# Trunk with mixer layers, dense FFN and top-two eight-expert MoE FFN

A Trainium2 kernel in Tile, and a series of changes to it. Each change is traced through the code, then its result is given.

The kernel keeps 256 tokens of width 1024 in `xs` and runs mixer layers, a dense FFN and a mixture of eight experts over them, streaming weight blocks through `raw`, `wh` and `wl` tiles as a high and a low part. In `moe`, one-hot matrices gather each expert's tokens into 128 slots; `gate_up` and `down` form the products on TensorE, and `scatter` or `scatters` adds them back into `xs`. Where `light[:, e]` is 1, the upper 64 slots carry the low parts of the lower 64, so that the third product is issued only under `tc.If(cnt[e] > 64)`. Inside `tc.manual_schedule` most work beside the weight products is placed by piece number: `on` puts it before a piece and `pe_on` behind one. Tile supplies the semaphores and hands out the slots of each tag, among them the shared `t2` scratch tiles and four PSUM banks each for "mm" and "dn".

## The inputs

The reference program's inputs, by name, type and shape:

~~~text
x: float32 [1, 256, 1024]
norm1_g: float32 [2, 1024]
w_in: float32 [2, 1024, 2048]
pool_w: float32 [2, 4, 64, 64]
pool_scale: float32 [2, 256]
sgu_ln_g: float32 [2, 512]
sgu_ln_b: float32 [2, 512]
sgu_w: float32 [2, 4, 128, 128]
sgu_b: float32 [2, 4, 128]
conv_w: float32 [2, 3, 256]
group_g: float32 [2, 1024]
w_out: float32 [2, 1024, 1024]
norm2_g: float32 [2, 1024]
ffn_w_gate: float32 [1, 1024, 3584]
ffn_w_up: float32 [1, 1024, 3584]
ffn_w_down: float32 [1, 3584, 1024]
router_w: float32 [1, 1024, 8]
router_b: float32 [1, 8]
moe_w_gate: float32 [1, 8, 1024, 3584]
moe_w_up: float32 [1, 8, 1024, 3584]
moe_w_down: float32 [1, 8, 3584, 1024]
final_g: float32 [1024]
~~~

## The kernel

This version passes the check below. Parts that the changes do not touch are left out, as marked.

~~~python
from contextlib import ExitStack
import concourse.bass as bass
import concourse.tile as tile
from concourse import mybir
from concourse._compat import with_exitstack
F32 = mybir.dt.float32
F32R = mybir.dt.float32r
BF16 = mybir.dt.bfloat16
I32 = mybir.dt.int32
AF = mybir.ActivationFunctionType
ALU = mybir.AluOpType
AX = mybir.AxisListType
PSUM = bass.MemoryType.PSUM
P = 128
D = 1024
T = 256
NB = T // P
KD = D // P
FF = 3584
NPAN = FF // 512
NE = 8
EPS = 1e-6
PAD = 16
OFF = 1000.0
NEG = -3.0e38
C_PS, C_CW, C_GA, C_GC, C_SB, C_RW = 0, 4, 16, 20, 24, 32
C_N1, C_N2 = 96, 112
C_WS = 128
N_PAR = C_WS + 2 * 4 * P
K_ID, K_IO, K_TRI, K_T8, K_SW, K_RC = 0, P, 2 * P, 3 * P, 3 * P + 64, 4 * P + 64
N_CON = K_RC
@with_exitstack
def trunk_kernel(ctx, tc, x, rows, rows_s, params, consts, pool_w, rb,
                 w_in, w_out, w_gate, w_up, w_down, m_gate, m_up, m_down, out):
    nc = tc.nc
    NRAW, NWC, NWH = 7, 5, 8
    cst = ctx.enter_context(tc.tile_pool(name="cst", bufs=1))
    wp = ctx.enter_context(tc.tile_pool(name="wp", bufs=2))
    sb = ctx.enter_context(tc.tile_pool(name="sb", bufs=2))
    mxs = ExitStack()
    mx = mxs.enter_context(tc.tile_pool(name="mx", bufs=1))
    ps = ctx.enter_context(tc.tile_pool(name="ps", bufs=4, space=PSUM))
    def bank(tag, name):
        return ps.tile([P, 512], F32, tag=tag, name=name)
    order = []
    def add_mixer(l):
        order.extend(w_in[l * 8 + i] for i in range(8))
        order.extend(w_out[l * 4 + i] for i in (1, 2, 0, 3))
# ... lines 49 to 65 left out
    def add_ffn(steps, g, u, d):
        for kind, e, n in steps:
            src = {"G": g, "U": u, "D": d}[kind]
            order.extend(src[(e * NPAN + n) * 2 + i] for i in range(2))
# ... lines 70 to 75 left out
    NW = len(order)
    extra = []
    HALF = (0, 2 * NW - 1)
    raws, conv, pos, slots = {}, {}, [0, 0, 0], {}
    def raw_tag(i):
        if extra:
            j = i - extra[1]
            if j < 2:
                return "xo", 2
            if (j - 2) % (NRAW + 1) == 0 and i < NW - 30:
                return "rx", 1
        return "raw", NRAW
    def w_dma(j, between=None):
        while pos[0] < min(j, NW):
# ... lines 90 to 96 left out
            t = pool.tile([P, 2048], F32, tag=tag, name=f"raw{i}", bufs=bufs)
# ... lines 98 to 105 left out
    def w_conv(j, eng=None):
        while pos[1] < min(j, 2 * NW):
# ... lines 108 to 110 left out
            h = wp.tile([P, 1024], F32R, tag="wh", name=f"wh{i}", bufs=NWH)
            lo = wp.tile([P, 1024], F32R, tag="wl", name=f"wl{i}", bufs=NWC)
# ... lines 113 to 123 left out
    def piece(k, hold=False):
        i = pos[2]
        pos[2] += 1
        w_dma(NW)
        if hold:
            assert i < pos[1]
        else:
            w_conv(i + NWC)
        h, lo = conv.pop(i)
        return (h.rearrange("p (k n) -> p k n", k=k), lo.rearrange("p (k n) -> p k n", k=k))
    def group(k, n):
        first = pos[2]
        w_conv(first + NWC)
        return [piece(k, True) for _ in range(n)]
    def release(chain, n=NWC):
        with ExitStack() as st:
            for ins in chain:
                st.enter_context(tc.issue_after(ins.ins))
            w_conv(min(pos[2] + NWC, pos[1] + n))
    def mm3(o, xh, xl, wh, wl, start, stop):
        nc.tensor.matmul(o, xh, wh, start=start, stop=False)
        nc.tensor.matmul(o, xl, wh, start=False, stop=False)
        nc.tensor.matmul(o, xh, wl, start=False, stop=stop)
    xs = cst.tile([P, NB, D], F32, name="xs")
    con = cst.tile([P, N_CON], F32, name="con")
    par = cst.tile([P, C_WS], F32, name="par")
    rcnt = mx.tile([P, 2, T], F32, name="rcnt")
    wsT = mx.tile([P, 2, 4, P], F32, name="wsT")
# ... lines 152 to 161 left out
    def load_rows(l, eng):
        lnr = mx.tile([P, D], F32, tag="lnr", name=f"lnr{l}")
        eng.dma_start(lnr, rows[l].partition_broadcast(P))
        gbr = mx.tile([P, 512], F32, tag="gbr", name=f"gbr{l}")
        eng.dma_start(gbr, rows_s[l].partition_broadcast(P))
        return lnr, gbr
    mix_rows = [load_rows(0, nc.sync)]
    ident = con[:, K_ID:K_ID + P]
    iotam = con[:, K_IO:K_IO + P]
    swap = con[:, K_SW:K_SW + P]
    tri8 = con[:, K_T8:K_T8 + 64].rearrange("p (j i) -> p j i", j=8)
    ones = mx.tile([P, P], F32, name="ones")
    nc.vector.memset(ones, 1.0)
    mhalf = cst.tile([P, 2], F32, name="mhalf")
    nc.vector.memset(mhalf, -0.5)
    nc.scalar.copy(mhalf[:, 1:2], mhalf[:, 0:1])
    ones_b = cst.tile([P, P], BF16, name="ones_b")
    nc.vector.memset(ones_b, 1.0)
    tri_b = cst.tile([P, P], BF16, name="tri_b")
    rwg = cst.tile([P, KD, NE], F32, name="rwg")
    def load_rest():
        nc.vector.tensor_copy(tri_b, con[:, K_TRI:K_TRI + P])
        nc.gpsimd.memset(wsT[64:, :, :, :64], 0.0)
        nc.vector.tensor_tensor(scg, par[:, C_PS:C_PS + 4], par[:, C_GA:C_GA + 4], op=ALU.mult)
        nc.vector.tensor_tensor(rwg, par[:, C_RW:C_RW + 64].rearrange("p (k e) -> p k e", k=KD),
                                par[:, C_N2 + 8:C_N2 + 16].unsqueeze(2).to_broadcast([P, KD, NE]), op=ALU.mult)
    pwbd = mx.tile([P, 2, 2, P], F32, name="pwbd")
    nc.gpsimd.memset(pwbd, 0.0)
# ... lines 190 to 193 left out
    rb_t = cst.tile([P, NE], F32, name="rb_t")
    nc.gpsimd.dma_start(rb_t, rb.partition_broadcast(P))
    scg = cst.tile([P, 4], F32, name="scg")
    apad = mx.tile([P, 2, PAD + T], F32, name="apad")
    nc.gpsimd.memset(apad[:, :, :PAD], 0.0)
    s_t = mx.tile([P, 2, PAD + T], F32, name="s_t")
    nc.gpsimd.memset(s_t[:, :, :PAD], 0.0)
    t_t = mx.tile([P, 2, PAD + T], F32, name="t_t")
    nc.gpsimd.memset(t_t[:, :, :PAD], 0.0)
    def col(name):
        return sb.tile([P, 1], F32, tag="col", name=name, bufs=24)
    def t2(name, dt=F32):
        return sb.tile([P, 512], dt, tag="t2", name=name, bufs=9)
    def rstd_of(ms, name, ins=False):
        r = col(name)
        i = nc.gpsimd.tensor_tensor(r, ms, mhalf[:, :1], op=ALU.pow)
        return (r, i) if ins else r
    last_junk = []
    def stats(b, nm, ins=False):
        junk = t2(f"junk{nm}{b}", BF16)
        last_junk[:] = [junk]
        ss = [col(f"ss{nm}{b}{i}") for i in range(2)]
        for i in range(2):
            q = slice(i * 512, (i + 1) * 512)
            nc.scalar.activation(junk, xs[:, b, q], AF.Square, scale=1.0 / 32.0, accum_out=ss[i])
        tot = col(f"tot{nm}{b}")
        nc.vector.scalar_tensor_tensor(tot, ss[0], EPS, ss[1], op0=ALU.add, op1=ALU.add)
        if ins:
            return (tot, *rstd_of(tot, f"rs{nm}{b}", True))
        return tot, rstd_of(tot, f"rs{nm}{b}")
    def transpose4(src, i, nm, tag="mm"):
        pt = bank(tag, f"tr{nm}")
        for c in range(4):
            nc.tensor.transpose(pt[:, c * P:(c + 1) * P], src[:, (i * 4 + c) * P:(i * 4 + c + 1) * P], ident)
        return pt
    def split(hi, lo, pt):
        return (nc.scalar.copy(hi, pt),
                nc.vector.tensor_tensor(lo, pt, hi.bitcast(F32), op=ALU.subtract))
    def big(name, dt=F32R):
        return sb.tile([P, KD, T], dt, tag="big", name=name, bufs=4)
    def scaled_T(b, nm, c0, hT, lT):
        pts = [transpose4(xs[:, b], i, f"{nm}{b}{i}").rearrange("p (c t) -> p c t", c=4) for i in range(2)]
        xg = []
        for i in range(2):
            g = par[:, c0 + i * 4:c0 + i * 4 + 4].unsqueeze(2).to_broadcast([P, 4, P])
            t = t2(f"xg{nm}{b}{i}").rearrange("p (c t) -> p c t", c=4)
            nc.vector.tensor_tensor(t, pts[i], g, op=ALU.mult)
            xg.append(t)
        for i in range(2):
            q = (slice(None), slice(i * 4, i * 4 + 4), slice(b * P, (b + 1) * P))
            ch = split(hT[q], lT[q], xg[i])
        return ch
    def token_products(acc, hT, lT, groups, between=None):
        k0 = 0
        for gi, n in enumerate(groups):
# ... lines 249 to 258 left out
    def channel_products(acc, hT, lT):
        for c in range(2):
            wh, wl = piece(8)
            o = acc[:, c * T:(c + 1) * T]
            for k in range(KD):
                nc.tensor.matmul(o, wh[:, k], hT[:, k], start=k == 0, stop=False)
                nc.tensor.matmul(o, wh[:, k], lT[:, k], start=False, stop=False)
                nc.tensor.matmul(o, wl[:, k], hT[:, k], start=False, stop=k == KD - 1)
        return acc
    def rms_row(rss, nm, tag):
        rr = mx.tile([P, 2, T], F32, tag="rr", name=f"rr{nm}")
        prr = bank(tag, f"prr{nm}")
        for b in range(NB):
            dg = t2(f"dg{nm}{b}")[:, :P]
            nc.vector.tensor_scalar(dg, ident, rss[b], None, op0=ALU.mult)
            nc.tensor.matmul(prr[:, b * P:(b + 1) * P], ones, dg, start=True, stop=True)
        nc.scalar.copy(rr[:, 0], prr[:, :T])
        nc.scalar.activation(rr[:, 1], prr[:, :T], AF.Square)
        return rr
    def mixer(l, hT, lT, tots, rss, after):
        def token_panel(nm, tag):
            acc = [bank(tag, f"{nm}{l}{b}") for b in range(NB)]
            token_products(acc, hT, lT, (3, 1) if nm == "v" else (1, 1, 1, 1))
            return acc
        def channel_panel(nm, tag="mm"):
            return channel_products(bank(tag, f"{nm}{l}"), hT, lT).rearrange("p (c t) -> p c t", c=2)
# ... lines 285 to 291 left out
        for b in range(NB):
            st = sb.tile([P, 8], F32, tag="st", name=f"st{l}{b}")
            nc.vector.bn_stats(st[:, :6], pv[b])
            mv = sb.tile([P, 2], F32, tag="mv", name=f"mv{l}{b}")
# ... lines 296 to 337 left out
        def sh(t, n):
            return slice(PAD - n, PAD + T - n)
# ... lines 340 to 348 left out
        def group_rstd(sq, nm):
            res = []
            pss = bank("mm", f"ssq{nm}{l}")
            for b in range(NB):
                for c in range(2):
                    nc.tensor.matmul(pss[:, b * P:(b + 1) * P], sq[:, c, b * P:(b + 1) * P], ones,
                                     start=c == 0, stop=c == 1)
            for b in range(NB):
                ms = col(f"ms{nm}{l}{b}")
                nc.vector.tensor_scalar(ms, pss[:, b * P:b * P + 1], 1.0 / 256.0, EPS, op0=ALU.mult, op1=ALU.add)
                res.append(rstd_of(ms, f"r{nm}{l}{b}"))
            return res
# ... lines 361 to 383 left out
            def cw(j):
                i = C_CW + l * 6 + j * 2 + c
                return par[:, i:i + 1]
# ... lines 387 to 400 left out
        def project(acc, b, k, w, first, last):
            wh, wl = w
            tk = slice(b * P, (b + 1) * P)
            for n in range(2):
                q = slice(n * 512, (n + 1) * 512)
                mm3(acc[b][n], yT[:, k, tk], yTl[:, k, tk], wh[:, 0, q], wl[:, 0, q], first, last)
        def project_out(acc, b, r):
            for n in range(2):
                q = slice(n * 512, (n + 1) * 512)
                nc.vector.scalar_tensor_tensor(xs[:, b, q], acc[b][n], r[b], xs[:, b, q], op0=ALU.mult, op1=ALU.add)
        def accs(tag, nm):
            return [[bank(tag, f"o{nm}{l}{b}{n}") for n in range(2)] for b in range(NB)]
# ... lines 413 to 425 left out
        if l == 1:
            mxs.close()
            extra[:] = [ctx.enter_context(tc.tile_pool(name="wx", bufs=1)), pos[0]]
# ... lines 429 to 444 left out
    def dense_ffn(hT, lT, rss, after):
        gact, hTs, acc = {}, {}, {}
        rB = None
        def v(t):
            return t.rearrange("p (c t) -> p c t", c=2)
        for kind, e, n in dense_steps:
# ... lines 451 to 467 left out
            elif kind == "U":
                for i in range(2):
                    pp = channel_products(bank("mm", f"U{n}{i}"), hT, lT)
                    if n == 0:
                        pt = bank("mm", f"gT{i}")
                        for b in range(NB):
                            for c in range(2):
                                nc.tensor.transpose(pt[:, c * T + b * P:c * T + (b + 1) * P],
                                                    gs[b][:, (i * 2 + c) * P:(i * 2 + c + 1) * P], ident)
                        gt = t2(f"sgT{i}")
                        nc.vector.tensor_tensor(v(gt), v(pt), rB, op=ALU.mult)
                    else:
                        gt = gact.pop((n, i))
                        nc.gpsimd.tensor_tensor(v(gt), v(gt), rB, op=ALU.mult)
                    nc.vector.tensor_tensor(gt, gt, pp, op=ALU.mult)
                    hh, hl = t2(f"hh{n}{i}", F32R), t2(f"hl{n}{i}", F32R)
                    split(hh, hl, gt)
                    hTs[n, i] = (v(hh), v(hl))
            else:
                if n == 0:
                    for b in range(NB):
                        for i in range(2):
                            acc[b, i] = bank("dn", f"dn{b}{i}")
                k0 = 0
                for g in (1, 3) if last else (1, 1, 1, 1):
                    ws = group(1, g) if g > 1 else [piece(1)]
                    for b in range(NB):
                        tk = slice(b * P, (b + 1) * P)
                        for j, (wh, wl) in enumerate(ws):
                            hh, hl = hTs[n, (k0 + j) // 2]
                            c = (k0 + j) % 2
                            for i in range(2):
                                q = slice(i * 512, (i + 1) * 512)
                                mm3(acc[b, i], hh[:, c, tk], hl[:, c, tk], wh[:, 0, q], wl[:, 0, q],
                                    n == 0 and k0 + j == 0, last and k0 + j == 3)
                        if last and k0 > 0:
                            with tc.high_priority():
                                for i in range(2):
                                    q = slice(i * 512, (i + 1) * 512)
                                    nc.vector.tensor_tensor(xs[:, b, q], acc[b, i], xs[:, b, q], op=ALU.add)
                            release(after(b))
                    k0 += g
    posm = cst.tile([P, NB, NE, 2], F32, name="posm")
    combx = cst.tile([P, NB, NE, 2], F32R, name="combx")
    light = cst.tile([P, NE], F32, name="light")
    heavy = cst.tile([P, NE], F32, name="heavy")
    pad_op = cst.tile([P, 1], F32, name="pad_op")
    h_t = cst.tile([P, 512], F32, name="h_t")
    cnti = cst.tile([P, NE], I32, name="cnti")
    cmax = cst.tile([P, 1], I32, name="cmax")
    lg = cst.tile([P, NB, NE], F32, name="lg")
    rank = cst.tile([P, NB, NE], F32, name="rank")
    selb = cst.tile([P, NB, NE], BF16, name="selb")
    rsx = cst.tile([P, NB, 2], F32R, name="rsx")
    last_pow = []
    def route_block(b, xh, xl):
        pts = [transpose4(xs[:, b], i, f"r{b}{i}") for i in range(2)]
        xT = []
        for i in range(2):
            t = t2(f"rT{b}{i}")
            if i == 0:
                nc.scalar.copy(t, pts[i])
            else:
                nc.vector.tensor_copy(t, pts[i])
            xT.append(t.rearrange("p (c t) -> p c t", c=4))
        _, rs, pw = stats(b, "r", True)
        plt = bank("mm", f"plt{b}")
        for k in range(KD):
            nc.tensor.matmul(plt[:NE, :P], rwg[:, k], xT[k // 4][:, k % 4], start=k == 0, stop=k == KD - 1)
        lt = sb.tile([NE, P], F32, tag="lt", name=f"lt{b}")
        nc.vector.tensor_copy(lt, plt[:NE, :P])
        plb = bank("mm", f"plb{b}")
        nc.tensor.transpose(plb[:, :NE], lt, ident[:NE, :NE])
        nc.vector.scalar_tensor_tensor(lg[:, b], plb[:, :NE], rs, rb_t, op0=ALU.mult, op1=ALU.add)
        li = lg[:, b].unsqueeze(1).to_broadcast([P, NE, NE])
        lj = lg[:, b].unsqueeze(2).to_broadcast([P, NE, NE])
        gt = sb.tile([P, NE, NE], F32, tag="r64", name=f"r_gt{b}", bufs=2)
        eq = sb.tile([P, NE, NE], F32, tag="r64", name=f"r_eq{b}", bufs=2)
# ... lines 546 to 548 left out
        nc.vector.tensor_tensor(gt, gt, eq, op=ALU.add)
        nc.vector.tensor_reduce(rank[:, b].unsqueeze(2), gt, axis=AX.X, op=ALU.add)
        v = nc.vector.tensor_scalar(selb[:, b], rank[:, b], 1.5, None, op0=ALU.is_lt)
        last_pow[:] = [pw]
        a = nc.scalar.copy(xh[:, b], xs[:, b])
        with tc.issue_after(pw.ins):
            nc.gpsimd.tensor_tensor(xl[:, b], xs[:, b], xh[:, b].bitcast(F32), op=ALU.subtract)
        nc.vector.tensor_copy(rsx[:, b, 0:1], rs)
        nc.vector.tensor_tensor(rsx[:, b, 1:2], rs, rsx[:, b, 0:1].bitcast(F32), op=ALU.subtract)
        return a, v
    def keep_warm(n):
        pw = bank("dn", "warm")
        for _ in range(n):
            nc.tensor.matmul(pw, ones_b, last_junk[0], start=True, stop=True)
# ... lines 563 to 575 left out
    def route_rest(pr):
        def s8(name):
            return cst.tile([P, NB, NE], F32, name=name)
        def s1(name):
            return cst.tile([P, NB, 1], F32, name=name)
        tmp, hot = s8("r_tmp"), [s8("r_o0"), s8("r_o1")]
        mx = [s1("r_m0"), s1("r_m1")]
        for r in range(2):
            nc.vector.tensor_scalar(hot[r], rank, float(r), None, op0=ALU.is_equal)
            nc.vector.tensor_tensor(tmp, hot[r], lg, op=ALU.mult)
            nc.vector.tensor_reduce(mx[r], tmp, axis=AX.X, op=ALU.add)
        ex, den, p1, p2 = s1("r_ex"), s1("r_den"), s1("r_p1"), s1("r_p2")
        nc.vector.tensor_tensor(ex, mx[1], mx[0], op=ALU.subtract)
        nc.scalar.activation(ex, ex, AF.Exp)
        nc.vector.tensor_scalar(den, ex, 1.0, None, op0=ALU.add)
        nc.vector.reciprocal(p1, den)
        nc.vector.tensor_tensor(p2, ex, p1, op=ALU.mult)
        comb = s8("r_comb")
        nc.vector.tensor_tensor(comb, hot[0], p1.to_broadcast([P, NB, NE]), op=ALU.mult)
        nc.vector.tensor_tensor(tmp, hot[1], p2.to_broadcast([P, NB, NE]), op=ALU.mult)
        nc.vector.tensor_tensor(comb, comb, tmp, op=ALU.add)
        nc.vector.tensor_copy(combx[:, :, :, 0], comb)
        nc.vector.tensor_tensor(combx[:, :, :, 1], comb, combx[:, :, :, 0].bitcast(F32), op=ALU.subtract)
        cm = cst.tile([P, 1], F32, name="r_cm")
        nc.vector.tensor_reduce(cm, pr[:, 16:24], axis=AX.X, op=ALU.max)
        nc.vector.tensor_copy(cmax, cm)
    def one_hot(p, nm):
        S = sb.tile([P, NB, 2, P], F32R, tag="S", name=f"S{nm}{p}", bufs=1)
        io = iotam.rearrange("p (h t) -> p h t", h=2).unsqueeze(1).to_broadcast([P, 2, 2, 64])
        for b in range(NB):
            nc.vector.tensor_tensor(S[:, b].rearrange("p j (h t) -> p j h t", h=2), io,
                                    posm[:, b, 2 * p:2 * p + 2].unsqueeze(3).to_broadcast([P, 2, 2, 64]),
                                    op=ALU.is_equal)
        return S
    def one_hot_T(S, e, nm):
        return slot_rest(slot_products(S, e, nm), e, nm)
    def slot_products(S, e, nm):
        j = e % 2
        pst = bank("mm", f"pst{nm}")
        for b in range(NB):
            nc.tensor.transpose(pst[:, b * P:(b + 1) * P], S[:, b, j].bitcast(F32), ident)
        for b in range(NB):
            nc.tensor.matmul(pst[:, T:T + 2], S[:, b, j], rsx[:, b], start=b == 0, stop=b == 1)
        for b in range(NB):
            nc.tensor.matmul(pst[:, T + 2:T + 4], S[:, b, j], combx[:, b, e], start=b == 0, stop=b == 1)
        return pst
    def slot_rest(pst, e, nm):
        ST = sb.tile([P, NB, P], F32R, tag="ST", name=f"ST{nm}", bufs=4)
        nc.scalar.copy(ST, pst[:, :T].rearrange("p (b t) -> p b t", b=NB))
        pv = pst[:, T:T + 4].rearrange("p (s h) -> p s h", h=2)
        rh = sb.tile([P, 2], F32, tag="rh", name=f"rh{nm}", bufs=2)
        rs = sb.tile([P, 2], F32, tag="rsl", name=f"rsl{nm}", bufs=4)
        nc.vector.tensor_copy(rh, pv[:, :, 0])
        nc.vector.tensor_tensor(rs, rh, pv[:, :, 1], op=ALU.add)
        et = sb.tile([P, P], F32, tag="et", name=f"et{nm}", bufs=1)
        nc.vector.scalar_tensor_tensor(et, swap, light[:, e:e + 1], ident, op0=ALU.mult, op1=ALU.add)
        E = sb.tile([P, P], F32, tag="E", name=f"E{nm}", bufs=4)
        nc.vector.tensor_scalar(E, et, rs[:, :1], None, op0=ALU.mult)
        return ST, rs, E
    def gather(S, xh, xl, i, X, nm, tag="mm"):
        px = gather_products(S, xh, xl, i, nm, tag)
        gather_high(px, i, X)
        gather_low(px, i, X)
    def gather_products(S, xh, xl, i, nm, tag):
        px = bank(tag, f"px{nm}{i}").rearrange("p (c j t) -> p c j t", c=2, j=2)
        for c in range(2):
            q = slice((i * 2 + c) * P, (i * 2 + c + 1) * P)
            for b in range(NB):
                r = S[:, b].rearrange("p j t -> p (j t)")
                o = px[:, c].rearrange("p j t -> p (j t)")
                nc.tensor.matmul(o, xh[:, b, q], r, start=b == 0, stop=False)
                nc.tensor.matmul(o, xl[:, b, q], r, start=False, stop=b == 1)
        return px
    def gather_high(px, i, X):
        for c in range(2):
            g = par[:, C_N2 + 8 + i * 2 + c:C_N2 + 9 + i * 2 + c]
            nc.scalar.activation(X[0][:, i * 2 + c], px[:, c], AF.Copy, scale=g)
    def gather_low(px, i, X):
        for c in range(2):
            g = par[:, C_N2 + 8 + i * 2 + c:C_N2 + 9 + i * 2 + c]
            nc.vector.scalar_tensor_tensor(X[1][:, i * 2 + c], px[:, c], g,
                                           X[0][:, i * 2 + c].bitcast(F32), op0=ALU.mult, op1=ALU.subtract)
    def fold_high(X, e):
        q = (slice(None), slice(None), e % 2, slice(64, P))
        nc.scalar.activation(X[0][q], X[0][q].bitcast(F32), AF.Copy, scale=heavy[:, e:e + 1])
    def fold_low(X, e):
        q = (slice(None), slice(None), e % 2, slice(64, P))
        nc.vector.scalar_tensor_tensor(X[0][q], X[1][q].bitcast(F32), light[:, e:e + 1], X[0][q].bitcast(F32),
                                       op0=ALU.mult, op1=ALU.add)
    def x_tiles(p, nm):
        if p % 2 and nm == "e":
            return [extra[0].tile([P, KD, 2, P], F32R, tag="xo", name=f"x{nm}{p}{i}", bufs=2) for i in range(2)]
        return [sb.tile([P, KD, 2, P], F32R, tag="big", name=f"x{nm}{p}{i}", bufs=4) for i in range(2)]
    def y_split(acc, rs, i, nm):
        yh, yl = t2(f"yh{nm}{i}", F32R), t2(f"yl{nm}{i}", F32R)
        nc.scalar.activation(yh, acc, AF.Copy, scale=rs[:, 1:2])
        nc.vector.scalar_tensor_tensor(yl, acc, rs[:, 1:2], yh.bitcast(F32), op0=ALU.mult, op1=ALU.subtract)
        return yh, yl
    def scatter(ys, i, nm):
        q = slice(i * 512, (i + 1) * 512)
        for b in range(NB):
            po = bank("mm", f"po{nm}{b}{i}")
            for m, (ST, y) in enumerate(ys):
                nc.tensor.matmul(po, ST[:, b], y[0], start=m == 0, stop=False)
                nc.tensor.matmul(po, ST[:, b], y[1], start=False, stop=m == len(ys) - 1)
            nc.vector.tensor_tensor(xs[:, b, q], po, xs[:, b, q], op=ALU.add)
    fin_row = []
    def moe(xh, xl, pr):
        gs, us, hTs, acc = {}, {}, {}, {}
        X, ST, rs, E, Sp, cnt, many = {}, {}, {}, {}, {}, {}, {}
        EN = mybir.EngineType
        mm = nc.tensor.matmul
        before, behind, now = {}, {}, [-1]
        def on(n, *todo):
            before.setdefault(n, []).extend(todo)
        def pe_on(n, *todo):
            behind.setdefault(n, []).extend(todo)
        def next_piece(k):
            now[0] += 1
            for f in before.pop(now[0], []):
                f()
            return piece(k)
        def piece_done():
            for f in behind.pop(now[0], []):
                f()
        def turn(e, n, s, pe, late):
            b = {}
            def cols(t):
                return t.rearrange("p (c t) -> p c t", c=4)
            def turned():
                g, u = gs.pop((e, n)), us.pop((e, n))
                b["g"], b["u"] = bank("mm", f"gt{e}{n}"), bank("mm", f"ut{e}{n}")
                for c in range(4):
                    q = slice(c * P, (c + 1) * P)
                    mm(b["g"][:, q], g[:, q], E[e], start=True, stop=True)
                for c in range(4):
                    q = slice(c * P, (c + 1) * P)
                    nc.tensor.transpose(b["u"][:, q], u[:, q], ident)
            def silu():
                b["sg"] = t2(f"esg{e}{n}")
                nc.scalar.activation(b["sg"], b.pop("g"), AF.Silu)
            def times():
                u, sg = b.pop("u"), b.pop("sg")
                with tc.If(many[e] > 64) as c:
                    nc.vector.tensor_tensor(h_t, u, sg, op=ALU.mult)
                    nc.vector.tensor_copy(pad_op, pad_op)
                with c.Else():
                    h = cols(h_t)[:, :, :64]
                    nc.vector.tensor_reduce(h, u.rearrange("p (c h t) -> p c t h", c=4, h=2), op=ALU.add, axis=AX.X)
                    nc.vector.tensor_tensor(h, h, cols(sg)[:, :, :64], op=ALU.mult)
            def high():
                b["hh"] = t2(f"ehh{e}{n}", F32R)
                nc.scalar.copy(b["hh"], h_t)
            def low():
                hh, h = cols(b.pop("hh")), cols(h_t)
                hl = cols(t2(f"ehl{e}{n}", F32R))
                with tc.If(many[e] > 64) as c:
                    nc.vector.tensor_tensor(hl, h, hh.bitcast(F32), op=ALU.subtract)
                with c.Else():
                    nc.vector.tensor_tensor(hh[:, :, 64:], h[:, :, :64], hh[:, :, :64].bitcast(F32), op=ALU.subtract)
                hTs[e, n] = (hh, hl)
            pe_on(s + pe, turned)
            for d, f in zip(late, (silu, times, high, low)):
                on(s + d, f)
        def begin(p):
            Sp[p] = one_hot(p, "e")
            X[p] = x_tiles(p, "e")
        def third(e, todo):
            with tc.If(cnt[e] > 64):
                for o, a, w in todo:
                    mm(o, a, w, start=False, stop=False)
        def splits(m, i, s):
            y = {}
            def high():
                y["h"] = t2(f"yhe{m}{i}", F32R)
                nc.scalar.activation(y["h"], acc[m][i], AF.Copy, scale=rs[m][:, 1:2])
            def low():
                y["l"] = t2(f"yle{m}{i}", F32R)
                nc.vector.scalar_tensor_tensor(y["l"], acc[m][i], rs[m][:, 1:2], y["h"].bitcast(F32),
                                               op0=ALU.mult, op1=ALU.subtract)
            on(s, high)
            on(s + 1, low)
            return y
        def scatters(ys, i, s, nm):
            q = slice(i * 512, (i + 1) * 512)
            for b in range(NB):
                o = {}
                def products(b=b, o=o):
                    o["p"] = bank("mm", f"po{nm}{b}{i}")
                    for k, (m, y) in enumerate(ys):
                        mm(o["p"], ST[m][:, b], y["h"], start=k == 0, stop=False)
                        mm(o["p"], ST[m][:, b], y["l"], start=False, stop=k == len(ys) - 1)
                def add(b=b, o=o):
                    nc.vector.tensor_tensor(xs[:, b, q], o.pop("p"), xs[:, b, q], op=ALU.add)
                pe_on(s + b, products)
                on(s + b + 2, add)
        def chunk(p, i, s):
            o = {}
            def products():
                o["p"] = gather_products(Sp[p], xh, xl, i, f"e{p}", "mm")
            pe_on(s, products)
            on(s + 1, lambda: gather_high(o["p"], i, X[p]))
            on(s + 2, lambda: gather_low(o.pop("p"), i, X[p]))
        def slots(p, s):
            for j in range(2):
                e, o = 2 * p + j, {}
                def products(e=e, o=o):
                    o["p"] = slot_products(Sp[p], e, f"e{e}")
                def rest(e=e, o=o):
                    ST[e], rs[e], E[e] = slot_rest(o.pop("p"), e, f"e{e}")
                pe_on(s + 2 * j, products)
                on(s + 2 * j + 1, rest)
        with tc.high_priority():
            begin(0)
            for i in range(4):
                gather(Sp[0], xh, xl, i, X[0], "e0", "dn")
            nc.vector.tensor_scalar(heavy, light, -1.0, 1.0, op0=ALU.mult, op1=ALU.add)
            nc.vector.tensor_copy(cnti, pr[:, 16:24])
            for e in range(2):
                fold_high(X[0], e)
                fold_low(X[0], e)
        for t in (pad_op, h_t):
            nc.vector.memset(t, 0.0)
        for e in range(NE):
            cnt[e], many[e] = (nc.values_load(cnti[0:1, e:e + 1], engines=[t], min_val=0, max_val=T)
                               for t in (EN.PE, EN.DVE))
        flat = [(e, n) for kind, e, n in moe_steps if kind == "G"]
        G0, U0, D0 = 0, 4, 8
        def gate_up(kind, e, n):
            p, j = e // 2, e % 2
            pp = bank("mm", f"{kind}e{e}{n}")
            todo = []
            for kh in range(4):
                wh, wl = next_piece(2)
                for k in range(2):
                    mm(pp, X[p][0][:, kh * 2 + k, j], wh[:, k], start=kh + k == 0, stop=False)
                    todo.append((pp, X[p][1][:, kh * 2 + k, j], wh[:, k]))
                    if kh * 2 + k < KD - 1:
                        mm(pp, X[p][0][:, kh * 2 + k, j], wl[:, k], start=False, stop=False)
                if kh < 3:
                    piece_done()
            third(e, todo)
            mm(pp, X[p][0][:, KD - 1, j], wl[:, 1], start=False, stop=True)
            piece_done()
            t = t2(f"e{kind}{e}{n}")
            if kind == "G":
                nc.scalar.copy(t, pp)
            else:
                nc.scalar.activation(t, pp, AF.Copy, scale=rs[e][:, :1])
            (gs if kind == "G" else us)[e, n] = t
        def down(e, n):
            if n == 0:
                acc[e] = [bank("dn", f"edn{e}{i}") for i in range(2)]
            hh, hl = hTs.pop((e, n))
            todo = []
            for kk in range(4):
                wh, wl = next_piece(1)
                for i in range(2):
                    q = slice(i * 512, (i + 1) * 512)
                    mm(acc[e][i], hh[:, kk], wh[:, 0, q], start=n == 0 and kk == 0, stop=False)
                    todo.append((acc[e][i], hl[:, kk], wh[:, 0, q]))
                if kk < 3:
                    for i in range(2):
                        mm(acc[e][i], hh[:, kk], wl[:, 0, i * 512:(i + 1) * 512], start=False, stop=False)
                    piece_done()
            third(e, todo)
            for i in range(2):
                mm(acc[e][i], hh[:, 3], wl[:, 0, i * 512:(i + 1) * 512], start=False, stop=n == NPAN - 1)
            piece_done()
        def down_last(e, n):
            hh, hl = hTs.pop((e, n))
            for i in range(2):
                todo = []
                for j2 in range(2):
                    wh, wl = next_piece(2)
                    for k in range(2):
                        kk = j2 * 2 + k
                        mm(acc[e][i], hh[:, kk], wh[:, k], start=False, stop=False)
                        todo.append((acc[e][i], hl[:, kk], wh[:, k]))
                    for k in range(2 - j2):
                        mm(acc[e][i], hh[:, j2 * 2 + k], wl[:, k], start=False, stop=False)
                    if j2 == 0:
                        piece_done()
                third(e, todo)
                mm(acc[e][i], hh[:, 3], wl[:, 1], start=False, stop=True)
                piece_done()
                y = y_split(acc[e][i], rs[e], i, f"e{e}")
                scatter([(ST[e], y)], i, "l")
        with tc.manual_schedule(engines={EN.PE, EN.Activation, EN.DVE, EN.SP}):
            for it, (e, n) in enumerate(flat):
                p, j = e // 2, e % 2
                s = now[0] + 1
                last = it == len(flat) - 1
                if it > 0:
                    turn(*flat[it - 1], s, G0, (G0 + 2, G0 + 2, U0, U0))
                if it == 0:
                    on(s + G0, lambda: route_rest(pr))
                    slots(0, s + G0)
                if j == 1 and p + 1 < NE // 2:
                    if n == 1:
                        on(s + D0, lambda p=p: begin(p + 1))
                    elif 2 <= n < 6:
                        chunk(p + 1, n - 2, s + D0 + 1)
                    elif n == 6:
                        for m in range(2):
                            on(s + G0 + 2 + 2 * m, lambda e=e, p=p, m=m: fold_high(X[p + 1], e + 1 + m))
                            on(s + G0 + 3 + 2 * m, lambda e=e, p=p, m=m: fold_low(X[p + 1], e + 1 + m))
                        slots(p + 1, s + D0)
                if j == 1 and n == 0 and p > 0:
                    for i in range(2):
                        ys = [(m, splits(m, i, s + (U0 + 1 if i else G0 + 1))) for m in (e - 3, e - 2)]
                        scatters(ys, i, s + (D0 if i else U0), f"e{e}")
                if e == NE - 1 and n == 5:
                    fin = extra[0].tile([P, D], F32, tag="rx", name="fin", bufs=1)
                    nc.scalar.dma_start(fin, rows[2].partition_broadcast(P))
                    fin_row[:] = [fin[:, :512], fin[:, 512:]]
                gate_up("G", e, n)
                gate_up("U", e, n)
                if last:
                    turn(e, n, s, D0, (D0 + 1, D0 + 1, D0 + 2, D0 + 3))
                if it > 0:
                    down(*flat[it - 1])
            for i in range(2):
                scatters([(e - 1, splits(e - 1, i, now[0] + 1 + i))], i, now[0] + 2 + i, f"e{e - 1}")
            down_last(e, n)
            for k in sorted(set(before) | set(behind)):
                for f in behind.pop(k, []) + before.pop(k, []):
                    f()
    def finish(nm):
        q = [slice(i * 512, (i + 1) * 512) for i in range(2)]
        xg = []
        for b in range(NB):
# ... lines 908 to 912 left out
        for i in range(2):
            for b in range(NB):
                nc.scalar.activation(junk[i], xs[:, b, q[i]], AF.Square, scale=1.0 / 32.0, accum_out=ss[b][i])
        rs = []
        for b in range(NB):
            tot = col(f"ft{nm}{b}")
            nc.vector.scalar_tensor_tensor(tot, ss[b][0], EPS, ss[b][1], op0=ALU.add, op1=ALU.add)
            rs.append(rstd_of(tot, f"fr{nm}{b}"))
        for b in range(NB):
            o = [t2(f"o{nm}{b}{i}") for i in range(2)]
            nc.scalar.activation(o[0], xg[b], AF.Copy, scale=rs[b])
            nc.vector.scalar_tensor_tensor(o[1], xs[:, b, q[1]], rs[b], fin_row[1], op0=ALU.mult, op1=ALU.mult)
            for i in range(2):
                (nc.scalar if i else nc.sync).dma_start(out[b * P:(b + 1) * P, q[i]], o[i])
    def overflow(xh, xl):
        cm = nc.values_load(cmax[0:1, 0:1], min_val=0, max_val=T)
        with tc.If(cm > P):
            nc.vector.tensor_scalar(posm, posm, -float(P), None, op0=ALU.add)
            for e in range(NE):
                if e % 2 == 0:
                    S = one_hot(e // 2, "v")
                    X = x_tiles(e // 2, "v")
                    for i in range(4):
                        gather(S, xh, xl, i, X, f"v{e}")
                ST, rs, _ = one_hot_T(S, e, f"v{e}")
                acc = [bank("dn", f"vdn{e}{i}") for i in range(2)]
                def conv3(src, k):
                    r = wp.tile([P, 2048], F32, tag="raw", name="vraw", bufs=NRAW)
                    nc.sync.dma_start(r, src)
                    res = []
                    for i in range(2):
                        h = wp.tile([P, 1024], F32R, tag="wh", name="vwh", bufs=NWH)
                        lo = wp.tile([P, 1024], F32R, tag="wl", name="vwl", bufs=NWC)
                        split(h, lo, r[:, i * 1024:(i + 1) * 1024])
                        res.append((h.rearrange("p (k n) -> p k n", k=k), lo.rearrange("p (k n) -> p k n", k=k)))
                    return res
# ... lines 949 to 976 left out
    def entry(nm, c0):
        hT, lT = big(f"hT{nm}"), big(f"lT{nm}")
        st = {}
        def after(b):
            with tc.high_priority():
                ch = scaled_T(b, nm, c0, hT, lT)
            st[b] = stats(b, nm)
            return ch
        return hT, lT, st, after
    def of(st, i):
        return [st[b][i] for b in range(NB)]
# ... lines 988 to 999 left out
    xh = sb.tile([P, NB, D], F32R, tag="big", name="xh", bufs=4)
    xl = sb.tile([P, NB, D], F32R, tag="big", name="xl", bufs=4)
    def after_r(b):
        with tc.high_priority():
            return route_block(b, xh, xl)
# ... lines 1005 to 1013 left out
def kernel(**inputs):
# ... lines 1015 to 1019 left out
    def up_blocks(w):
        n, _, c = w.shape
        a = w.reshape(n, 2, 4, P, c // 512, 512).transpose(0, 4, 1, 3, 2, 5)
        return cc(a).reshape(-1, P, 2048)
    def down_blocks(w):
        n, r, _ = w.shape
        a = w.reshape(n, r // 256, 2, P, 1024).transpose(0, 1, 3, 2, 4)
        return cc(a).reshape(-1, P, 2048)
    def col_blocks(w):
        return cc(w.reshape(KD, P, 2, P).transpose(1, 2, 0, 3)).reshape(1, P, 2048)
# ... lines 1030 to 1084 left out
    args = [nc.dram_tensor(k, v.shape, mybir.dt.from_np(v.dtype), kind="ExternalInput").ap()
            for k, v in arrays.items()]
    args.append(nc.dram_tensor("out_0_dram", (T, D), F32, kind="ExternalOutput").ap())
# ... lines 1088 to 1092 left out
~~~

## The check

Each version is built for the chip and then run in the instruction-level simulator with its race detector on. The run must end, and the outputs must be finite and agree with the reference within bounds. A version can fail by a data race (a PSUM bank conflict among them), a semaphore race, a deadlock, NaN or inf, wrong values, a read of memory that it has not written, or a refusal by the build. The simulator fills memory that was never written with NaN and refuses most reads of bytes that still belong to an earlier tile. Tile gives a tile its slot at its first write; tiles of one tag take their slots in the order in which the code first writes them, while other ready work may be reordered; a deadlock over slots is found when the kernel is built.

## Change 1, to the kernel above

~~~diff
--- before.py
+++ after.py
@@ -203,7 +203,7 @@
     def col(name):
         return sb.tile([P, 1], F32, tag="col", name=name, bufs=24)
     def t2(name, dt=F32):
-        return sb.tile([P, 512], dt, tag="t2", name=name, bufs=9)
+        return sb.tile([P, 512], dt, tag="t2", name=name, bufs=10)
     def rstd_of(ms, name, ins=False):
         r = col(name)
         i = nc.gpsimd.tensor_tensor(r, ms, mhalf[:, :1], op=ALU.pow)
@@ -511,8 +511,7 @@
     combx = cst.tile([P, NB, NE, 2], F32R, name="combx")
     light = cst.tile([P, NE], F32, name="light")
     heavy = cst.tile([P, NE], F32, name="heavy")
-    pad_op = cst.tile([P, 1], F32, name="pad_op")
-    h_t = cst.tile([P, 512], F32, name="h_t")
+    nlight = cst.tile([P, NE], F32, name="nlight")
     cnti = cst.tile([P, NE], I32, name="cnti")
     cmax = cst.tile([P, 1], I32, name="cmax")
     lg = cst.tile([P, NB, NE], F32, name="lg")
@@ -705,37 +704,29 @@
             def turned():
                 g, u = gs.pop((e, n)), us.pop((e, n))
                 b["g"], b["u"] = bank("mm", f"gt{e}{n}"), bank("mm", f"ut{e}{n}")
-                for c in range(4):
-                    q = slice(c * P, (c + 1) * P)
-                    mm(b["g"][:, q], g[:, q], E[e], start=True, stop=True)
-                for c in range(4):
-                    q = slice(c * P, (c + 1) * P)
-                    nc.tensor.transpose(b["u"][:, q], u[:, q], ident)
+                for src, o in ((g, b["g"]), (u, b["u"])):
+                    for c in range(4):
+                        q = slice(c * P, (c + 1) * P)
+                        mm(o[:, q], src[:, q], E[e], start=True, stop=True)
             def silu():
                 b["sg"] = t2(f"esg{e}{n}")
                 nc.scalar.activation(b["sg"], b.pop("g"), AF.Silu)
             def times():
-                u, sg = b.pop("u"), b.pop("sg")
-                with tc.If(many[e] > 64) as c:
-                    nc.vector.tensor_tensor(h_t, u, sg, op=ALU.mult)
-                    nc.vector.tensor_copy(pad_op, pad_op)
-                with c.Else():
-                    h = cols(h_t)[:, :, :64]
-                    nc.vector.tensor_reduce(h, u.rearrange("p (c h t) -> p c t h", c=4, h=2), op=ALU.add, axis=AX.X)
-                    nc.vector.tensor_tensor(h, h, cols(sg)[:, :, :64], op=ALU.mult)
+                b["h"] = t2(f"eh{e}{n}")
+                nc.vector.tensor_tensor(b["h"], b.pop("u"), b.pop("sg"), op=ALU.mult)
             def high():
                 b["hh"] = t2(f"ehh{e}{n}", F32R)
-                nc.scalar.copy(b["hh"], h_t)
+                nc.scalar.copy(b["hh"], b["h"])
             def low():
-                hh, h = cols(b.pop("hh")), cols(h_t)
-                hl = cols(t2(f"ehl{e}{n}", F32R))
-                with tc.If(many[e] > 64) as c:
-                    nc.vector.tensor_tensor(hl, h, hh.bitcast(F32), op=ALU.subtract)
-                with c.Else():
-                    nc.vector.tensor_tensor(hh[:, :, 64:], h[:, :, :64], hh[:, :, :64].bitcast(F32), op=ALU.subtract)
+                b["hl"] = t2(f"ehl{e}{n}", F32R)
+                nc.vector.tensor_tensor(b["hl"], b["h"], b["hh"].bitcast(F32), op=ALU.subtract)
+            def fold_h():
+                hh, hl, h = (b.pop(k).rearrange("p (c t) -> p c t", c=4) for k in ("hh", "hl", "h"))
+                nc.vector.scalar_tensor_tensor(hh[:, :, 64:], hh[:, :, 64:].bitcast(F32), nlight[:, e:e + 1],
+                                               h[:, :, 64:], op0=ALU.mult, op1=ALU.add)
                 hTs[e, n] = (hh, hl)
             pe_on(s + pe, turned)
-            for d, f in zip(late, (silu, times, high, low)):
+            for d, f in zip(late, (silu, times, high, low, fold_h)):
                 on(s + d, f)
         def begin(p):
             Sp[p] = one_hot(p, "e")
@@ -794,11 +785,9 @@
             for e in range(2):
                 fold_high(X[0], e)
                 fold_low(X[0], e)
-        for t in (pad_op, h_t):
-            nc.vector.memset(t, 0.0)
+        nc.vector.tensor_scalar(nlight, light, -1.0, None, op0=ALU.mult)
         for e in range(NE):
-            cnt[e], many[e] = (nc.values_load(cnti[0:1, e:e + 1], engines=[t], min_val=0, max_val=T)
-                               for t in (EN.PE, EN.DVE))
+            cnt[e] = nc.values_load(cnti[0:1, e:e + 1], engines=[mybir.EngineType.PE], min_val=0, max_val=T)
         flat = [(e, n) for kind, e, n in moe_steps if kind == "G"]
         G0, U0, D0 = 0, 4, 8
         def gate_up(kind, e, n):
@@ -810,18 +799,15 @@
                 for k in range(2):
                     mm(pp, X[p][0][:, kh * 2 + k, j], wh[:, k], start=kh + k == 0, stop=False)
                     todo.append((pp, X[p][1][:, kh * 2 + k, j], wh[:, k]))
-                    if kh * 2 + k < KD - 1:
-                        mm(pp, X[p][0][:, kh * 2 + k, j], wl[:, k], start=False, stop=False)
+                for k in range(1 if kh == 3 else 2):
+                    mm(pp, X[p][0][:, kh * 2 + k, j], wl[:, k], start=False, stop=False)
                 if kh < 3:
                     piece_done()
             third(e, todo)
             mm(pp, X[p][0][:, KD - 1, j], wl[:, 1], start=False, stop=True)
             piece_done()
             t = t2(f"e{kind}{e}{n}")
-            if kind == "G":
-                nc.scalar.copy(t, pp)
-            else:
-                nc.scalar.activation(t, pp, AF.Copy, scale=rs[e][:, :1])
+            nc.scalar.copy(t, pp)
             (gs if kind == "G" else us)[e, n] = t
         def down(e, n):
             if n == 0:
@@ -867,10 +853,10 @@
                 s = now[0] + 1
                 last = it == len(flat) - 1
                 if it > 0:
-                    turn(*flat[it - 1], s, G0, (G0 + 2, G0 + 2, U0, U0))
+                    turn(*flat[it - 1], s, G0, (G0 + 1, G0 + 2, G0 + 3, U0, U0 + 1))
                 if it == 0:
-                    on(s + G0, lambda: route_rest(pr))
-                    slots(0, s + G0)
+                    on(s + G0 + 2, lambda: route_rest(pr))
+                    slots(0, s + U0)
                 if j == 1 and p + 1 < NE // 2:
                     if n == 1:
                         on(s + D0, lambda p=p: begin(p + 1))
@@ -892,7 +878,7 @@
                 gate_up("G", e, n)
                 gate_up("U", e, n)
                 if last:
-                    turn(e, n, s, D0, (D0 + 1, D0 + 1, D0 + 2, D0 + 3))
+                    turn(e, n, s, D0, (D0 + 1, D0 + 1, D0 + 2, D0 + 3, D0 + 3))
                 if it > 0:
                     down(*flat[it - 1])
             for i in range(2):
~~~

The change removes the two `tc.If(many[e] > 64)` branches and `h_t` from `turn`, runs `u` through `E[e]` unscaled, adds `fold_h` with `nlight`, reschedules `route_rest` and `slots`, and gives `t2` ten buffers. Two things are to be checked: whether `fold_h` leaves in `hh[:, :, 64:]` what `down` needs for light and heavy experts, and whether ten `t2` slots suffice for the manual order.

Both `g` and `u` leave `gate_up` by `nc.scalar.copy(t, pp)` and pass through `E[e]` in `turned`, which supplies `rs` once and, where `light` is 1, the sum of the two slot halves in each half. `times` writes all 512 columns of `b["h"]`. `low`, at `U0`, takes `hl` from the untouched `hh`; `fold_h`, at `U0 + 1`, then writes `hh[:, :, 64:]` as `hh * nlight + h`. With `nlight` at -1 this is the rounding remainder, the low part that `down` needs where `third` is skipped. With 0 it is `h` again.

`turned`, behind piece `s`, is the last reader of the previous G and U. In a pass with `splits`, `h`, `hh`, `hl`, G and four y tiles stand at `s + 4`: eight. At `s + 5`, `fold_h` comes first and ends `h`; two `yhe` tiles then make nine. Ten slots cover that, and the tenth takes the 2048 bytes that `h_t` gave up.

`combx` is written at `s + 2`, ahead of the products at `s + 4`, and `E[0]` is set at `s + 5`, a pass before `turned` reads it.

Verdict: it passes the check.

Result: the version passed the check.

## Change 2, on top of change 1

~~~diff
--- before.py
+++ after.py
@@ -681,8 +681,7 @@
     fin_row = []
     def moe(xh, xl, pr):
         gs, us, hTs, acc = {}, {}, {}, {}
-        X, ST, rs, E, Sp, cnt, many = {}, {}, {}, {}, {}, {}, {}
-        EN = mybir.EngineType
+        X, ST, rs, E, Sp, cnt = {}, {}, {}, {}, {}, {}
         mm = nc.tensor.matmul
         before, behind, now = {}, {}, [-1]
         def on(n, *todo):
@@ -699,8 +698,6 @@
                 f()
         def turn(e, n, s, pe, late):
             b = {}
-            def cols(t):
-                return t.rearrange("p (c t) -> p c t", c=4)
             def turned():
                 g, u = gs.pop((e, n)), us.pop((e, n))
                 b["g"], b["u"] = bank("mm", f"gt{e}{n}"), bank("mm", f"ut{e}{n}")
@@ -807,7 +804,10 @@
             mm(pp, X[p][0][:, KD - 1, j], wl[:, 1], start=False, stop=True)
             piece_done()
             t = t2(f"e{kind}{e}{n}")
-            nc.scalar.copy(t, pp)
+            if kind == "G":
+                nc.scalar.copy(t, pp)
+            else:
+                nc.scalar.activation(t, pp, AF.Copy, scale=rs[e][:, :1])
             (gs if kind == "G" else us)[e, n] = t
         def down(e, n):
             if n == 0:
@@ -847,6 +847,7 @@
                 piece_done()
                 y = y_split(acc[e][i], rs[e], i, f"e{e}")
                 scatter([(ST[e], y)], i, "l")
+        EN = mybir.EngineType
         with tc.manual_schedule(engines={EN.PE, EN.Activation, EN.DVE, EN.SP}):
             for it, (e, n) in enumerate(flat):
                 p, j = e // 2, e % 2
~~~

The change drops `many` and `cols`, moves the assignment of `EN` down to the manual schedule, and copies the "U" product out with `scale=rs[e][:, :1]`. Two things are to be checked: whether `u` carries the factor `rs[e][:, :1]` exactly once after its product with `E[e]` in `turned`, and whether `rs[e]` is set by `slot_rest` before `gate_up` first reads it.

`slot_rest` builds `nc.vector.tensor_scalar(E, et, rs[:, :1], None, op0=ALU.mult)`, so row t of `E[e]` carries `rs` of slot t. `turned` issues `mm(o[:, q], src[:, q], E[e], start=True, stop=True)` for `g` and for `u`; the Trainium skill's page "TensorE: Matmul & The Clock Gate" gives a matmul as `lhsT.T @ rhs`, so each slot row of the source is multiplied by `rs` there. The new branch copies `u` out with `scale=rs[e][:, :1]`, which has already multiplied the same rows. `g`, still a plain copy, gets `rs` once; `u` gets it squared.

For expert 0, `slots(0, s + U0)` puts `rest` before piece `s + 5`, while `gate_up("U", e, n)` reads `rs[e]` after piece `s + 7`. For later pairs, `slots(p + 1, s + D0)` sets `rs` in the pass with n equal to 6 of the pair before. The read is ordered.

`times` therefore forms silu of the correct gate times `u` with one factor too many. `rs` comes from `rsx`, the token's reciprocal RMS, and nothing divides it out before `down` and `scatters`, so every token's expert sum in `xs` is off by that factor.

Verdict: it gives wrong values.

Result: the version gave wrong values.

~~~text
output 0 (1, 256, 1024): relative error 1.062e-01 (under 2e-2 is asked for); farthest at (0, 255, 469): -0.8444765210151672 for -1.3888838291168213
~~~

## Change 3, on top of change 1

This one passes the check and is taken as given; a later change starts from it.

~~~diff
--- before.py
+++ after.py
@@ -681,8 +681,7 @@
     fin_row = []
     def moe(xh, xl, pr):
         gs, us, hTs, acc = {}, {}, {}, {}
-        X, ST, rs, E, Sp, cnt, many = {}, {}, {}, {}, {}, {}, {}
-        EN = mybir.EngineType
+        X, ST, rs, E, Sp, cnt = {}, {}, {}, {}, {}, {}
         mm = nc.tensor.matmul
         before, behind, now = {}, {}, [-1]
         def on(n, *todo):
@@ -699,8 +698,6 @@
                 f()
         def turn(e, n, s, pe, late):
             b = {}
-            def cols(t):
-                return t.rearrange("p (c t) -> p c t", c=4)
             def turned():
                 g, u = gs.pop((e, n)), us.pop((e, n))
                 b["g"], b["u"] = bank("mm", f"gt{e}{n}"), bank("mm", f"ut{e}{n}")
@@ -847,6 +844,7 @@
                 piece_done()
                 y = y_split(acc[e][i], rs[e], i, f"e{e}")
                 scatter([(ST[e], y)], i, "l")
+        EN = mybir.EngineType
         with tc.manual_schedule(engines={EN.PE, EN.Activation, EN.DVE, EN.SP}):
             for it, (e, n) in enumerate(flat):
                 p, j = e // 2, e % 2
~~~

## Change 4, to the kernel above

~~~diff
--- before.py
+++ after.py
@@ -705,12 +705,10 @@
             def turned():
                 g, u = gs.pop((e, n)), us.pop((e, n))
                 b["g"], b["u"] = bank("mm", f"gt{e}{n}"), bank("mm", f"ut{e}{n}")
-                for c in range(4):
-                    q = slice(c * P, (c + 1) * P)
-                    mm(b["g"][:, q], g[:, q], E[e], start=True, stop=True)
-                for c in range(4):
-                    q = slice(c * P, (c + 1) * P)
-                    nc.tensor.transpose(b["u"][:, q], u[:, q], ident)
+                for src, o in ((g, b["g"]), (u, b["u"])):
+                    for c in range(4):
+                        q = slice(c * P, (c + 1) * P)
+                        mm(o[:, q], src[:, q], E[e], start=True, stop=True)
             def silu():
                 b["sg"] = t2(f"esg{e}{n}")
                 nc.scalar.activation(b["sg"], b.pop("g"), AF.Silu)
~~~

The change merges the two loops in `turned`, so that `u` is multiplied by `E[e]` where it was transposed with `ident`. Two things are to be checked: whether `u` is scaled by `rs[e][:, :1]` exactly once across `gate_up` and `turned`, and whether the two halves of a light expert's `u` are summed exactly once across `E[e]` and the `tensor_reduce` in `times`.

In `gate_up`, the "U" product is copied out by `nc.scalar.activation(t, pp, AF.Copy, scale=rs[e][:, :1])`, so each slot row of `u` already holds its `rs`. `E[e]` is `et` times `rs[:, :1]`, row by row, and `et` is `ident` plus `swap` times `light`. With `E[e]` as the moving operand for `u`, every row is multiplied by `rs` a second time. Even where `light` is 0 and `et` is just `ident`, `u` arrives in `times` with `rs` squared, while `g`, a plain copy, carries it once.

`sg` comes from `g` through `E[e]`, and the Else branch uses only `cols(sg)[:, :, :64]`, so `E[e]` is what sums the two halves of a light expert's `g`. It now does the same for `u`, leaving the sum in both halves. `tensor_reduce` over `p c t h` then adds those halves: twice the sum.

The squared factor enters first, in `turned`, and touches every expert; the doubling follows in `times`, for light ones only. Nothing up to `down` and the add into `xs` removes either factor, so the expert outputs are wrong.

Verdict: it gives wrong values.

Result: the version gave wrong values.

~~~text
output 0 (1, 256, 1024): relative error 7.937e-02 (under 2e-2 is asked for); farthest at (0, 54, 489): -0.3223394453525543 for 0.19387376308441162
~~~

## Change 5, on top of change 3

~~~diff
--- before.py
+++ after.py
@@ -701,10 +701,12 @@
             def turned():
                 g, u = gs.pop((e, n)), us.pop((e, n))
                 b["g"], b["u"] = bank("mm", f"gt{e}{n}"), bank("mm", f"ut{e}{n}")
-                for src, o in ((g, b["g"]), (u, b["u"])):
-                    for c in range(4):
-                        q = slice(c * P, (c + 1) * P)
-                        mm(o[:, q], src[:, q], E[e], start=True, stop=True)
+                for c in range(4):
+                    q = slice(c * P, (c + 1) * P)
+                    mm(b["g"][:, q], g[:, q], E[e], start=True, stop=True)
+                for c in range(4):
+                    q = slice(c * P, (c + 1) * P)
+                    nc.tensor.transpose(b["u"][:, q], u[:, q], ident)
             def silu():
                 b["sg"] = t2(f"esg{e}{n}")
                 nc.scalar.activation(b["sg"], b.pop("g"), AF.Silu)
~~~

The change splits the loop in `turned` in two, so that `g` is still multiplied by `E[e]` while `u` is transposed with `ident`. Two things are to be checked: whether `u` receives the factor `rs[e][:, :1]` somewhere between `gate_up` and `times`, and whether a light expert's two halves of `u` are summed before `times` multiplies them by `b["sg"]`.

In the version it starts from, `gate_up` copies both products out with `nc.scalar.copy(t, pp)`, so neither `g` nor `u` holds `rs` when `turned` takes it. `E[e]`, which is `et` times `rs[:, :1]`, was the one place where that factor entered. The diff keeps it for `g` and gives `u` the call `nc.tensor.transpose(b["u"][:, q], u[:, q], ident)`, which only moves values. `times` multiplies `b["u"]` by `b["sg"]` with no scale operand, so `h` lacks the factor `rs` for every expert, light or heavy.

For a light expert, `fold_high` and `fold_low` have put the low part of X into slots 64 and up, so `u` there is the low part's product and must be added to the lower half. `E[e]` did that through `swap`; `ident` does not, and `times` holds no reduction. `fold_h` then replaces the upper half by its rounding remainder, which loses the low product.

That loss is the smaller fault and needs a light expert. The missing `rs` comes first: from `times` on, each slot's `h` is off by its token's reciprocal RMS, and `down` and `scatters` carry that into `xs`.

Verdict: it gives wrong values.

Result: the version gave wrong values.

~~~text
output 0 (1, 256, 1024): relative error 1.802e-01 (under 2e-2 is asked for); farthest at (0, 29, 814): -0.47587791085243225 for -1.3816872835159302
~~~
